# A change to a kernel

A Trainium2 kernel in Tile. Each change is traced through the code before it is run; then its result is given, and at the end why.

## The inputs

From the reference program:

~~~python
D_MODEL = 1024
BATCH = 1
SEQ = 1024
DEPTH = 1
DEC_BATCH = 8
DEC_SEQ = 4
PAST_LEN = 256
PAGE_SIZE = 128
SB_HEADS = 8
SB_HEAD_DIM = D_MODEL // 16
SB_DIM = SB_HEADS * SB_HEAD_DIM
SB_Q_BLOCK = 128
SB_BIAS_LO = -7.0
SB_BIAS_HI = -5.0
GDN_HEADS = 4
GDN_HEAD_DIM = D_MODEL // 8
GDN_DIM = GDN_HEADS * GDN_HEAD_DIM
CONV_WIDTH = 4
CONV_DIM = 3 * GDN_DIM
GDN_CHUNK = 64
D_FF = 4 * D_MODEL
NORM_EPS = 1e-6
L2_EPS = 1e-6
IN_SPLITS = (SB_DIM, SB_DIM, SB_DIM, CONV_DIM, GDN_DIM, GDN_HEADS, GDN_HEADS, D_MODEL, D_MODEL)
IN_DIM = sum(IN_SPLITS)
kernel_name = "stickbreak_gdn_parallel_hybrid_step"
F32 = jnp.float32
~~~

The reference program's inputs, by name, type and shape:

~~~text
x_prompt: float32 [1, 1024, 1024]
x_sample: float32 [8, 4, 1024]
cache_k: float32 [1, 20, 128, 8, 64]
cache_v: float32 [1, 20, 128, 8, 64]
page_table: int32 [8, 2]
state_conv: float32 [1, 8, 3, 1536]
state_ssm: float32 [1, 8, 4, 128, 128]
norm_mix_w: float32 [1, 1024]
w_in: float32 [1, 1024, 5640]
sb_bias: float32 [1, 8]
conv_w: float32 [1, 4, 1536]
a_log: float32 [1, 4]
dt_bias: float32 [1, 4]
gdn_norm_w: float32 [1, 128]
w_pa: float32 [1, 512, 1024]
w_pb: float32 [1, 512, 1024]
w_o: float32 [1, 1024, 1024]
norm_mlp_w: float32 [1, 1024]
w_up: float32 [1, 1024, 4096]
w_down: float32 [1, 4096, 1024]
norm_final_w: float32 [1024]
~~~

## The kernel

This version passes the check below. Parts that the changes do not touch are left out, as marked.

~~~python
from contextlib import ExitStack
import concourse.bass as bass
import concourse.tile as tile
from concourse import mybir
from concourse.masks import make_identity
from concourse._compat import with_exitstack
F32 = mybir.dt.float32
F32R = mybir.dt.float32r
I32 = mybir.dt.int32
I64 = mybir.dt.int64
AF = mybir.ActivationFunctionType
ALU = mybir.AluOpType
AX = mybir.AxisListType
PSUM = bass.MemoryType.PSUM
DRAM = bass.MemoryType.DRAM
P = 128
D = 1024
NP = 1024
NS = 32
T = NP + NS
NSEQ = 8
NQ = 4
CH = [(0, 384), (384, 384), (768, 288)]
CX = [(0, 256), (256, 256), (512, 256), (768, 288)]
KT = D // P
FF = 4096
NH = 8
HD = 64
GH = 4
NC = NP // P
EPS = 1e-6
L2_EPS = 1e-6
@with_exitstack
def hybrid_step(ctx, tc, x_prompt, x_sample, cache_k, cache_v, page_table, state_conv, state_ssm,
# ... lines 35 to 39 left out
    V, S_, G, PE, SY = nc.vector, nc.scalar, nc.gpsimd, nc.tensor, nc.sync
    def pool(name, bufs=1, stack=ctx, side=None, space=None):
        kw = {} if space is None else {"space": space}
        if side is not None:
            kw["side"] = side
        return stack.enter_context(tc.tile_pool(name=name, bufs=bufs, reuse_waits="tile", **kw))
# ... lines 46 to 50 left out
    dr = ctx.enter_context(tc.tile_pool(name="dr", bufs=1, space=DRAM))
# ... lines 52 to 55 left out
    def dtile(name, f=False):
        if f:
            return psf.tile([P, 512], F32, tag="f", name=name)
        return psd.tile([P, 512], F32, tag="d", name=name)
    def gtile(name):
        return psg.tile([P, 512], F32, tag="g", name=name)
    def ttile(name):
        return pst.tile([P, 512], F32, tag="t", name=name)
# ... lines 64 to 67 left out
    nrow = sp.tile([8, P], F32, name="nrow", bufs=1)
    SY.dma_start(nrow, norm_mix_w.rearrange("o (k p) -> (o k) p", p=P))
    vrow = sp.tile([P, P], F32, name="vrow", bufs=1)
# ... lines 71 to 76 left out
    for t in range(9):
        xn = sp.tile([P, D], F32, tag="xn", name=f"xn{t}", bufs=9)
# ... lines 79 to 81 left out
    ident = cst.tile([P, P], F32, name="ident")
    make_identity(nc, ident)
    ones = cst.tile([P, P], F32, name="ones")
    V.memset(ones, 1.0)
    powc = cst.tile([P, 2], F32, name="powc")
    V.memset(powc[:, 0:1], -0.5)
    V.memset(powc[:, 1:2], 0.5)
    def tr(out, in_, k=P):
        PE.transpose(out, in_, ident[:k, :k])
    def rpow(out, in_, which, n):
        G.tensor_tensor(out, in_, powc[: out.shape[0], which:which + 1].to_broadcast([out.shape[0], n]), op=ALU.pow)
    wq = [None]
    def load_w(src, name, wp=wpool):
        st = wp.tile([P, 8, P], F32, tag="wst", name=f"ws_{name}", bufs=1)
# ... lines 96 to 98 left out
        hi = wp.tile([P, 8, P], F32R, tag="wh", name=f"wh_{name}")
        lo = wp.tile([P, 8, P], F32R, tag="wl", name=f"wl_{name}")
# ... lines 101 to 107 left out
    def dense(pt, wh, wl, xh, xl, n):
        nk = len(wh)
        for k in range(nk):
            PE.matmul(pt[:, :n], lhsT=wh[k], rhs=xh[k], start=(k == 0), stop=False)
            PE.matmul(pt[:, :n], lhsT=wh[k], rhs=xl[k], start=False, stop=False)
            PE.matmul(pt[:, :n], lhsT=wl[k], rhs=xh[k], start=False, stop=(k == nk - 1))
    def spill(name):
        if dbg is not None and name in dbg:
            return dbg[name]
        return dr.tile([KT, P, T], F32, name=name)
    xT_d, o_d, x1_d = spill("xT_d"), spill("o_d"), spill("x1_d")
    gA_d, gB_d = spill("gA_d"), spill("gB_d")
    z_d = dr.tile([GH, P, NP], F32, name="z_d")
    q_d = dr.tile([4, P, NP], F32, name="q_d")
    k_d = dr.tile([4, P, NP], F32, name="k_d")
    v_d = dr.tile([4, P, NC, P], F32, name="v_d")
    cg_d = dr.tile([GH, NC, P], F32, name="cg_d")
    ms_d = dr.tile([GH, 4, NC, 32, 32], F32, name="ms_d")
    tv_d = dr.tile([GH, 4, NC, 32, 32], F32, name="tv_d")
    nps = gtile("nps")
    tr(nps[:, :8], nrow, 8)
    nmw = cst.tile([P, 8], F32, name="nmw")
# ... lines 130 to 132 left out
    vec = cst.tile([P, P], F32, name="vec")
    V.tensor_copy(vec, vps[:, :P])
    mlw = vec[:, 8:16]
    def cwv(j, i):
        c = 16 + 12 * j + i
        return vec[:, c:c + 1]
    gnw = vec[:, 64:65]
    R = keep.tile([P, T], F32, name="R")
    rstd = cst.tile([P, 9], F32, name="rstd")
    sst_ = cst.tile([P, 9], F32, name="sst_")
    us = keep.tile([P, 12, NSEQ, 7], F32, name="us")
    cvs = keep.tile([P, 12, 27], F32, name="cvs")
    zs = keep.tile([P, GH, NS], F32, name="zs")
    gsm = keep.tile([NS, 1, GH], F32, name="gsm")
    bsm = keep.tile([NS, 1, GH], F32, name="bsm")
    qsT = keep.tile([P, 4, NS], F32, name="qsT")
    ksT = keep.tile([P, 4, NS], F32, name="ksT")
    vsT = keep.tile([P, 4, NS], F32, name="vsT")
    m84 = keep.tile([P, 8], F32, name="m84")
    blk = keep.tile([P, 32, 4], F32, name="blk")
    lblk = keep.tile([P, P], F32, name="lblk")
    ublk = keep.tile([P, P], F32, name="ublk")
# ... lines 155 to 159 left out
    for c in (3, 2, 1, 0):
        xhc[c] = xp.tile([P, KT, CX[c][1]], F32R, name=f"xh{c}")
        xlc[c] = xp.tile([P, KT, CX[c][1]], F32R, name=f"xl{c}")
# ... lines 163 to 165 left out
    def token_sum(t):
        n = P if t < 8 else NS
        junk = sp.tile([P, D], F32, tag="junk", name=f"junk{t}", bufs=1)
        S_.activation(junk[:n], xns[t][:n], AF.Square, accum_out=sst_[:n, t:t + 1])
        V.tensor_scalar(sst_[:n, t:t + 1], sst_[:n, t:t + 1], 1.0 / D, EPS, op0=ALU.mult, op1=ALU.add)
    def finish_r(t):
        n = P if t < 8 else NS
        rpow(rstd[:n, t:t + 1], sst_[:n, t:t + 1], 0, 1)
        dg = sp.tile([P, P], F32, tag="dg", name=f"dg{t}")
        V.tensor_scalar(dg[:n, :n], ident[:n, :n], rstd[:n, t:t + 1], None, op0=ALU.mult)
        prb = gtile(f"prb{t}")
        PE.matmul(prb[:, :n], lhsT=ones[:n, :], rhs=dg[:n, :n], start=True, stop=True)
        V.tensor_copy(R[:, t * P:t * P + n], prb[:, :n])
    for t in range(9):
# ... lines 180 to 182 left out
        xw = sp.tile([P, KT, P], F32, tag="xw", name=f"xw{t}")
        xs = sp.tile([P, KT, P], F32, tag="xs", name=f"xs{t}")
# ... lines 185 to 206 left out
    scp = sp.tile([24, 1536], F32, name="scp", bufs=1)
# ... lines 208 to 212 left out
    sctx.close()
    def proj(jobs, f=False, wp=wpool, ws=None):
        if ws is None:
            ws = [load_w(winv[:, :, col:col + P], name, wp) for col, name, _ in jobs]
        for c, (o, n) in enumerate(CX):
            for (wh, wl), (_, name, evac) in zip(ws, jobs):
                pt = dtile(f"pd_{name}_{c}", f)
                dense(pt, [wh[:, k] for k in range(KT)], [wl[:, k] for k in range(KT)],
                      [xhc[c][:, k] for k in range(KT)], [xlc[c][:, k] for k in range(KT)], n)
                evac(c, o, n, pt)
    gw = pool("gw", stack=gctx, side="right")
    gk = pool("gk", stack=gctx, side="right")
    lmask = gk.tile([P, P], F32, name="lmask")
# ... lines 226 to 228 left out
    sel4 = gk.tile([P, P], F32, name="sel4")
    idm = gk.tile([P, 32], F32, name="idm")
    V.tensor_reduce(idm, ident.rearrange("p (a i) -> p i a", i=32), axis=AX.X, op=ALU.add)
    V.tensor_copy(sel4.rearrange("p (a i) -> p a i", i=32), idm.unsqueeze(1).to_broadcast([P, 4, 32]))
    triu = gk.tile([P, P], F32, name="triu")
    V.memset(triu, 1.0)
    G.affine_select(triu, triu, pattern=[[1, P]], compare_op=ALU.is_ge, fill=0.0, base=0, channel_multiplier=-1)
    alr = cst.tile([P, GH], F32, name="alr")
    dtr = cst.tile([P, GH], F32, name="dtr")
# ... lines 238 to 241 left out
    abn = gk.tile([P, NC, 8], F32, name="abn")
    abs_ = gk.tile([NS, 8], F32, name="abs_")
    gn = gk.tile([P, NC, GH], F32, name="gn")
    beta = gk.tile([P, NC, GH], F32, name="beta")
    cg = gk.tile([P, NC, GH], F32, name="cg")
    ecg = gk.tile([P, NC, GH], F32, name="ecg")
    ncg = gk.tile([P, NC, GH], F32, name="ncg")
    egl = gk.tile([P, NC, GH], F32, name="egl")
    egc = gk.tile([P, NC, GH], F32, name="egc")
    def gates(a_in, b_in, g_out, beta_out, shp, name):
        n = shp[0]
        xx = gk.tile(shp, F32, name=f"xx{name}")
        V.tensor_tensor(xx, a_in, dtr[:n].unsqueeze(1).to_broadcast(shp), op=ALU.add)
        ax = gk.tile(shp, F32, name=f"ax{name}")
        S_.activation(ax, xx, AF.Abs)
        S_.activation(ax, ax, AF.Exp, scale=-1.0)
        S_.activation(ax, ax, AF.Ln, bias=1.0)
        V.scalar_tensor_tensor(xx.rearrange("p a b -> p (a b)"), xx.rearrange("p a b -> p (a b)"), 0.0,
                               ax.rearrange("p a b -> p (a b)"), op0=ALU.max, op1=ALU.add)
        V.tensor_tensor(g_out, xx, alr[:n].unsqueeze(1).to_broadcast(shp), op=ALU.mult)
        S_.activation(beta_out, b_in, AF.Sigmoid)
    def decays():
        abT = gk.tile([8, NP], F32, tag="t32", name="abT")
        abT2 = gk.tile([8, NS], F32, name="abT2")
        wabr = gk.tile([P, KT, 8], F32, tag="ob", name="wabr")
        nc.scalar.dma_start(wabr, winv[:, :, 3584:3592])
        wab = gk.tile([P, KT, 40], F32R, tag="tv", name="wab")
# ... lines 269 to 271 left out
        for c, (o, n) in enumerate(CX):
# ... lines 273 to 276 left out
            ab2 = gk.tile([8, 384], F32, tag="x2", name=f"ab2{c}")
# ... lines 278 to 308 left out
        cgT = gk.tile([32, P], F32, tag="jk", name="cgT")
        V.tensor_copy(cgT, pct[0:32, 0:P])
        SY.dma_start(cg_d.rearrange("h c p -> c h p"), cgT)
    def conv_job(i, name):
        up = uc.tile([P, NP + 3], F32, tag="up", name=f"up{name}", bufs=2)
        V.memset(up[:, 0:3], 0.0)
        cv = uc.tile([P, NP], F32, tag="cv", name=f"cv{name}", bufs=3)
# ... lines 316 to 329 left out
    def z_job(h):
        z = zp.tile([P, T], F32, tag="zz", name=f"z{h}")
        def evac(c, o, n, pt):
            V.tensor_tensor(z[:, o:o + n], pt[:, :n], R[:, o:o + n], op=ALU.mult)
            if c == 3:
                S_.activation(z, z, AF.Silu)
                G.tensor_copy(zs[:, h, :], z[:, NP:T])
                SY.dma_start(z_d[h], z[:, 0:NP])
        return 3072 + h * P, f"z{h}", evac
    def tr8(src, name, mk=ttile):
        ts_ = []
        for hf in range(2):
            pt = mk(f"t8_{name}_{hf}")
            for c in range(4):
                tr(pt[:, c * P:(c + 1) * P], src[:, (hf * 4 + c) * P:(hf * 4 + c + 1) * P])
            ts_.append(pt)
        return ts_
    def c8(ap):
        return ap.rearrange("p (c f) -> p c f", f=P)
    def odd(ap):
        return ap.rearrange("p (a b f) -> p a b f", b=2, f=32)[:, :, 1, :]
    def gdn_head(h):
# ... lines 352 to 360 left out
        jk_ = gk.tile([P, P], F32, tag="jk", name=f"jk{h}")
        rs_ = gk.tile([P, 64], F32, tag="rs_", name=f"rs_{h}")
        for i, (src, tag) in enumerate(((kT, "ms"), (qT, "tv"))):
            sq = gk.tile([P, NP], F32, tag=tag, name=f"sq{i}{h}")
            S_.activation(sq, src, AF.Square)
            for hf in range(2):
                sqt = gk.tile([P, 512], F32, tag="x2", name=f"sqt{i}{h}{hf}")
# ... lines 368 to 372 left out
        kn = gk.tile([P, NP], F32, tag="kn", name=f"kn{h}")
        sk = gk.tile([P, NC], F32, tag="sk", name=f"sk{h}", bufs=2)
        rq2 = gk.tile([P, NC], F32, tag="rq2", name=f"rq2{h}", bufs=2)
# ... lines 376 to 381 left out
        rk2 = gk.tile([P, NC], F32, tag="rk2", name=f"rk2{h}", bufs=2)
        V.reciprocal(rk2, sk)
        rk = gk.tile([P, NC], F32, tag="rk", name=f"rk{h}", bufs=2)
        rpow(rk, rk2, 1, NC)
        s1 = gk.tile([P, NC], F32, tag="s1", name=f"s1{h}", bufs=2)
        s2 = gk.tile([P, NC], F32, tag="s2", name=f"s2{h}", bufs=2)
        s3 = gk.tile([P, NC], F32, tag="s3", name=f"s3{h}", bufs=2)
# ... lines 389 to 392 left out
        E1 = gk.tile([P, NP], F32, tag="E1", name=f"E1{h}", bufs=2)
        E2 = gk.tile([P, NP], F32, tag="E2", name=f"E2{h}", bufs=2)
# ... lines 395 to 418 left out
        M, AT = E1, E2
        ms = gk.tile([32, 32, 32], F32, tag="ms", name=f"ms{h}")
        tv = gk.tile([32, 32, 32], F32, tag="tv", name=f"tv{h}")
# ... lines 422 to 428 left out
        for k in range(31):
            nr = 31 - k
            ob = gk.tile([32, 256], F32, tag="ob", name=f"ob{h}_{k}")
# ... lines 432 to 436 left out
        t32 = gk.tile([P, NP], F32, tag="t32", name=f"t32{h}")
# ... lines 438 to 441 left out
        vb = gk.tile([P, NP], F32, tag="vb", name=f"vb{h}")
# ... lines 443 to 445 left out
        qe = gk.tile([P, NP], F32, tag="cgb", name=f"cgb{h}")
# ... lines 447 to 449 left out
        U = gk.tile([P, NP], F32, tag="U", name=f"U{h}")
        V.transpose(U, t32)
        nw = gk.tile([P, NP], F32, tag="nw", name=f"nw{h}")
        cs_ = [slice(c * P, (c + 1) * P) for c in range(NC)]
        ml = gk.tile([P, NC, P], F32, tag="ms", name=f"ml{h}")
        V.tensor_tensor(ml, c8(M), lmask.unsqueeze(1).to_broadcast([P, NC, P]), op=ALU.mult)
        xf = gk.tile([P, NP], F32, tag="tv", name=f"xf{h}")
# ... lines 457 to 465 left out
        tz = gk.tile([32, NC, 32], F32, tag="ob", name=f"tz{h}")
# ... lines 467 to 472 left out
        x2 = gk.tile([64, 512], F32, tag="x2", name=f"x2{h}")
# ... lines 474 to 479 left out
        for hf in range(2):
            hs = slice(hf * 512, (hf + 1) * 512)
            p5 = gtile(f"wt{h}_{hf}")
            for i in range(4):
                c = hf * 4 + i
                kb = gk.tile([P, P], F32, tag="kb", name=f"kb{h}_{c}", bufs=2)
# ... lines 486 to 489 left out
        f_ = gk.tile([P, NC], F32, tag="f_", name=f"f{h}", bufs=2)
        st = None
        for c in range(NC):
# ... lines 493 to 497 left out
            y2 = gk.tile([P, P], F32, tag="y2", name=f"y2{h}_{c}", bufs=2)
            V.tensor_scalar(y2, p6[:, 0:P], egc[:, c, h:h + 1], None, op0=ALU.mult)
            yv = gk.tile([P, P], F32, tag="yv", name=f"yv{h}_{c}", bufs=2)
# ... lines 501 to 503 left out
            sn = gk.tile([P, P], F32, tag="st", name=f"st{h}_{c}", bufs=2)
# ... lines 505 to 516 left out
        zl = gk.tile([P, NP], F32, tag="cgb", name=f"zl{h}")
# ... lines 518 to 544 left out
    ms8 = dk.tile([P, NSEQ, NSEQ, 4], F32, name="ms8")
# ... lines 546 to 548 left out
    sst = dk.tile([P, NSEQ, GH, P], F32, name="sst")
    for s in range(NSEQ):
        SY.dma_start(sst[:, s], state_ssm[0, s].rearrange("h k v -> k h v"))
    cs = dk.tile([P, 12, NS], F32, name="cs")
    csv = cs.rearrange("p i (s t) -> p i s t", s=8)
    ct = dk.tile([P, 12, NS], F32, name="ct")
# ... lines 555 to 562 left out
    for b in range(3):
# ... lines 564 to 566 left out
        cvo = dk.tile([27, 512], F32, tag="cvo", name=f"cvo{b}")
# ... lines 568 to 575 left out
    for i, src in enumerate((qd, kd, vd)):
        tr(ptn[:, i * P:(i + 1) * P], src)
    qkv = dk.tile([P, 3 * P], F32, name="dqkv")
    S_.activation(qkv, ptn[:, 0:3 * P], AF.Copy)
    knd = qkv[:, P:2 * P]
    sq2 = dk.tile([P, 2, P], F32, name="dsq2")
    V.tensor_tensor(sq2.rearrange("p a b -> p (a b)"), qkv[:, 0:2 * P], qkv[:, 0:2 * P], op=ALU.mult)
    dss = dk.tile([P, 2], F32, name="dss")
    V.tensor_reduce(dss, sq2, axis=AX.X, op=ALU.add)
    V.tensor_scalar(dss, dss, L2_EPS, None, op0=ALU.add)
    drq2 = dk.tile([P, 1], F32, name="drq2")
    V.tensor_scalar(drq2, dss[:, 0:1], float(P), None, op0=ALU.mult)
    V.reciprocal(drq2, drq2)
    drk2 = dk.tile([P, 1], F32, name="drk2")
    V.reciprocal(drk2, dss[:, 1:2])
    drk = dk.tile([P, 1], F32, name="drk")
    rpow(drk, drk2, 1, 1)
    dg_ = dk.tile([P, 1], F32, name="dg_")
    db_ = dk.tile([P, 1], F32, name="db_")
# ... lines 595 to 597 left out
    gb = dk.tile([P, P], F32, name="dgb")
# ... lines 599 to 604 left out
    dcg = dk.tile([P, 2], F32, name="dcg")
    V.tensor_copy(dcg, pcd[:, 160:162])
    egb = dk.tile([P, 32], F32, name="egb")
    S_.activation(egb, pcd[:, P:P + 32], AF.Exp)
    dE = dk.tile([P, P], F32, name="dE")
# ... lines 610 to 612 left out
    dE1 = dk.tile([P, P], F32, name="dE1")
    V.tensor_tensor(dE1, dE, lblk, op=ALU.mult)
    V.tensor_tensor(dE, dE, ublk, op=ALU.mult)
    decg = dk.tile([P, 1], F32, name="decg")
    S_.activation(decg, dcg[:, 0:1], AF.Exp)
    degc = dk.tile([P, 1], F32, name="degc")
    V.tensor_tensor(degc, dcg[:, 1:2], dcg[:, 0:1], op=ALU.subtract)
    S_.activation(degc, degc, AF.Exp)
    ds1 = dk.tile([P, 1], F32, name="ds1")
    ds2 = dk.tile([P, 1], F32, name="ds2")
    ds3 = dk.tile([P, 1], F32, name="ds3")
# ... lines 624 to 629 left out
    dM = dk.tile([P, P], F32, name="dM")
    V.scalar_tensor_tensor(dM, pkk[:, 0:P], ds2, dE1, op0=ALU.mult, op1=ALU.mult)
    dA = dk.tile([P, P], F32, name="dA")
# ... lines 633 to 635 left out
    dMT = dk.tile([P, P], F32, name="dMT")
    V.tensor_copy(dMT, pmt[:, 0:P])
    pks = gtile("dks")
    for i, i0 in enumerate((4, 0)):
        kz = dk.tile([P, GH, NSEQ, NS], F32, tag="big", name=f"kz{i}")
# ... lines 641 to 646 left out
    dr_ = dk.tile([P, P], F32, name="dr_")
    V.tensor_scalar(dr_, qkv[:, 2 * P:3 * P], ds1, None, op0=ALU.mult)
    V.scalar_tensor_tensor(dr_, pks[:, 0:P], ds3, dr_, op0=ALU.mult, op1=ALU.add)
    dqs = dk.tile([P, P], F32, name="dqs")
    V.tensor_scalar(dqs, pks[:, P:2 * P], decg, None, op0=ALU.mult)
    dy = dr_
    for it in range(3):
        py = gtile(f"dy{it}")
        PE.matmul(py[:, 0:P], lhsT=dMT, rhs=dy, start=True, stop=True)
        dy = dk.tile([P, P], F32, tag="dyt", name=f"dyt{it}", bufs=2)
# ... lines 657 to 659 left out
    don = dk.tile([P, P], F32, name="don")
    V.tensor_tensor(don, pod[:, 0:P], dqs, op=ALU.add)
    dj = dk.tile([P, P], F32, name="dj")
    df = dk.tile([P, 1], F32, name="df")
# ... lines 664 to 672 left out
    dot = dk.tile([P, GH, NS], F32, name="dot")
# ... lines 674 to 676 left out
    dkp = dk.tile([P, P], F32, name="dkp")
    V.tensor_scalar(dkp, knd, degc, None, op0=ALU.mult)
    vexp = dk.tile([P, NSEQ, P], F32, tag="big", name="vexp")
# ... lines 680 to 695 left out
    sbb = cst.tile([P, NH], F32, name="sbb")
    nc.scalar.dma_start(sbb, sb_bias.to_broadcast([P, NH]))
    for p in range(4):
        for nm, col, keep_s in (("q", 0, qsT), ("k", 512, ksT), ("v", 1024, vsT)):
            f = fk.tile([P, T], F32, tag="ft", name=f"{nm}f{p}", bufs=3)
            def ev(c, o, n, pt, f=f):
                with tc.high_priority():
                    V.tensor_tensor(f[:, o:o + n], pt[:, :n], R[:, o:o + n], op=ALU.mult)
# ... lines 704 to 707 left out
            if nm != "q":
                nt = fk.tile([P, NP], F32, tag="ft", name=f"nt{nm}{p}", bufs=3)
# ... lines 710 to 715 left out
    idx = bk.tile([P, 16], I32, name="idx")
    nc.scalar.dma_start(idx, page_table.rearrange("s g -> (s g)").unsqueeze(0).to_broadcast([P, 16]))
    rowi = bk.tile([P, 16], I32, name="rowi")
    G.iota(rowi, pattern=[[0, 16]], base=0, channel_multiplier=1)
    V.tensor_scalar(idx, idx, P, None, op0=ALU.mult)
# ... lines 721 to 723 left out
    brow = bk.tile([P, 1], F32, name="brow")
    t48 = bk.tile([P, 8], F32, name="t48")
    V.tensor_tensor(t48, sbb, m84, op=ALU.mult)
    V.tensor_reduce(brow, t48, axis=AX.X, op=ALU.add)
    mnew = bk.tile([P, 4], F32, name="mnew")
    V.tensor_reduce(mnew, lblk.rearrange("p (b t) -> p t b", t=4), axis=AX.X, op=ALU.add)
    m4 = bk.tile([P, 4], F32, name="m4")
    V.tensor_reduce(m4, ident.rearrange("p (b t) -> p t b", t=4), axis=AX.X, op=ALU.add)
    sgrp = bk.tile([P, 4], F32, name="sgrp")
# ... lines 733 to 735 left out
    sel = bk.tile([P, 4, 4], F32, name="sel")
# ... lines 737 to 739 left out
    for nm, srcT, pt, dst in (("k", ksT, pns[0], nk_sample), ("v", vsT, pns[1], nv_sample)):
        for p in range(4):
            tr(pt[0:NS, p * P:(p + 1) * P], srcT[:, p, :])
        t_ = bk.tile([NS, 512], F32, name=f"{nm}s_nat")
# ... lines 744 to 747 left out
    qbd = bk.tile([P, NSEQ, 4, 8, 4], F32, name="qbd")
# ... lines 749 to 753 left out
    osT = bk.tile([P, 4, NS], F32, name="osT")
    vgs = {}
    for g in range(2):
        psc = ttile(f"dsc{g}")
        kts = []
        for s4 in range(4):
            s = 4 * g + s4
            kg = bk.tile([P, 2, 512], F32, tag="kg", name=f"kg{s}", bufs=2)
            for pg in range(2):
                G.indirect_dma_start(kg[:, pg, :], None, ckf, bass.IndirectOffsetOnAxis(ap=idx[:, 2 * s + pg:2 * s + pg + 1], axis=0))
            kt = bk.tile([P, 4, 260], F32, tag="kts", name=f"kts{s}", bufs=6)
# ... lines 765 to 772 left out
        for s4 in range(4):
            s = 4 * g + s4
            vgs[s] = vk.tile([P, 2, 512], F32, tag="vg", name=f"vg{s}", bufs=4)
# ... lines 776 to 782 left out
        ds_ = bk.tile([P, n], F32, tag="ds", name=f"ds{g}", bufs=2)
        S_.activation(ds_, psc[:, 0:n], AF.Sigmoid, bias=brow, scale=HD ** -0.5)
        V.tensor_tensor(ds_[:, 256:260], ds_[:, 256:260], mnew, op=ALU.mult)
        da = bk.tile([P, n], F32, tag="da", name=f"da{g}")
        V.tensor_scalar(da, ds_, -1.0, 1.0, op0=ALU.mult, op1=ALU.add)
        dp = bk.tile([P, n], F32, tag="dp", name=f"dp{g}")
# ... lines 789 to 791 left out
        wx = bk.tile([P, 8, 4], F32, tag="wx", name=f"wx{g}")
# ... lines 793 to 799 left out
        dw = bk.tile([P, 2, P], F32, tag="dw", name=f"dw{g}")
        S_.activation(dw.rearrange("p a b -> p (a b)"), pw[:, 0:2 * P], AF.Copy)
        dwn = bk.tile([32, P], F32, tag="dwn", name=f"dwn{g}")
# ... lines 803 to 811 left out
        om = bk.tile([P, 8, HD], F32, tag="om", name=f"om{g}")
# ... lines 813 to 822 left out
    def attn_load(hh):
        p, a = hh // 2, hh % 2
        rs = slice(64 * a, 64 * a + 64)
        qs = ak.tile([P, NP], F32R, tag="qs", name=f"qs{hh}")
        kh = ak.tile([P, NP], F32R, tag="kh", name=f"kh{hh}")
        kl = ak.tile([P, NP], F32R, tag="kl", name=f"kl{hh}")
        def load2(src, name):
            t_ = ak.tile([P, NP], F32, tag="qd", name=f"{name}{hh}", bufs=1)
            for r in range(2):
                SY.dma_start(t_[64 * r:64 * r + 64], src[p, rs])
            return t_
# ... lines 834 to 840 left out
    def weights(hh, i, qs, kh, kl):
        n = P * (i + 1)
        qsl = slice(i * P, n)
        s = ak.tile([P, NP], F32, tag="s", name=f"s{hh}_{i}", bufs=6)
# ... lines 845 to 852 left out
        am = ak.tile([P, NP], F32, tag="am", name=f"am{hh}_{i}", bufs=2)
        G.tensor_scalar(am[:, :n], s[:, :n], -1.0, 1.0, op0=ALU.mult, op1=ALU.add)
        pr = ak.tile([P, NP], F32, tag="pr", name=f"pr{hh}_{i}")
# ... lines 856 to 859 left out
        wt = ak.tile([P, NP], F32, tag="wt", name=f"wt{hh}_{i}", bufs=2)
# ... lines 861 to 867 left out
    def load_v(p):
        vn = ak.tile([P, NC, P], F32, tag="vn", name=f"vn{p}", bufs=2)
        SY.dma_start(vn, v_d[p])
        return vn
    def attn_head(hh, vn):
# ... lines 873 to 875 left out
        oT = ak.tile([P, NC // 2, P], F32, tag="oT", name=f"oT{hh}")
# ... lines 877 to 905 left out
    for j in range(KT):
        for b, gd in ((0, gA_d), (1, gB_d)):
            last = j == KT - 1 and b == 1
            gt = R if last else fk.tile([P, T], F32, tag="ft", name=f"gt{b}_{j}", bufs=3)
            def ev(c, o, n, pt, gt=gt):
                with tc.high_priority():
                    V.tensor_tensor(gt[:, o:o + n], pt[:, :n], R[:, o:o + n], op=ALU.mult)
# ... lines 913 to 916 left out
    ofb0 = zp.tile([P, 4, 256], F32, tag="zz", name="ofb0")
# ... lines 918 to 921 left out
    oah3 = oa3.tile([P, T], F32R, name="oah3")
    oal3 = oa3.tile([P, T], F32R, name="oal3")
    tbp = pool("tbp", stack=tbctx)
    z2p = pool("z2p", stack=tbctx)
    ofs = oa3.tile([P, NS], F32, name="ofs")
# ... lines 927 to 932 left out
    def dense4(pt, w_, jj, xh_, xl_, n):
        cs_ = slice(jj * P, (jj + 1) * P)
        dense(pt, [w_[0][:, k, cs_] for k in range(4)], [w_[1][:, k, cs_] for k in range(4)], xh_, xl_, n)
    tbs = [tbp.tile([P, T], F32, name=f"tb{j}") for j in range(KT)]
# ... lines 937 to 939 left out
    def ob_tiles(c):
        obh[c] = obp.tile([P, 4, CX[c][1]], F32R, name=f"obh{c}")
        obl[c] = obp.tile([P, 4, CX[c][1]], F32R, name=f"obl{c}")
# ... lines 943 to 947 left out
    for c, (o, n) in enumerate(CX):
        if c == 0:
            continue
        for k in range(4):
            st = obp.tile([P, 288], F32, tag="of", name=f"ofb{c}{k}", bufs=3)
# ... lines 953 to 976 left out
    for k in range(2):
        st = (zp if k == 0 else z2p).tile([P, T], F32, tag="zz", name=f"ofa{k}")
# ... lines 979 to 991 left out
    for k in range(3):
        oh = oap.tile([P, T], F32R, name=f"oah{k}")
        ol = oap.tile([P, T], F32R, name=f"oal{k}")
        if k == 2:
            st = oap.tile([P, T], F32, name="ofa2")
# ... lines 997 to 1000 left out
        V.tensor_tensor(ol, st, oh.bitcast(F32), op=ALU.subtract)
# ... lines 1002 to 1004 left out
    for jp in range(4):
        wa = load_w(wpav[:, :, jp * 256:(jp + 1) * 256], f"pa{jp}")
        for jj in range(2):
            j = 2 * jp + jj
            mh = mp.tile([P, T], F32R, name=f"mh{j}")
            ml_ = mp.tile([P, T], F32R, name=f"ml{j}")
            ga = gap.tile([P, T], F32, tag="ga", name=f"ga{j}")
# ... lines 1012 to 1029 left out
    HN = T // 2
    QN = T // 4
# ... lines 1032 to 1043 left out
    h_d = dr.tile([FF // P, P, T], F32, name="h_d")
    NPL = 3
    hc_d = dr.tile([FF // P // 2 - NPL, 7, P, HN], F32, name="hc_d")
    def by_group(ap, g):
        return ap.rearrange("p (h g n) -> p g h n", h=2, g=2)[:, g]
    def split(src, hi, lo):
        S_.activation(hi, src, AF.Copy)
        V.tensor_tensor(lo, src, hi.bitcast(F32), op=ALU.subtract)
    def load_8(src, name):
        wh = wop.tile([P, 8, P], F32R, tag="wh", name=f"wh_{name}")
        wl = wop.tile([P, 8, P], F32R, tag="wl", name=f"wl_{name}")
        for q in range(2):
            qs_ = slice(4 * q, 4 * q + 4)
            st = wop.tile([P, 4, P], F32, tag="wst", name=f"ws_{name}{q}")
            SY.dma_start(st, src[:, qs_, :])
            with tc.high_priority():
                split(st, wh[:, qs_], wl[:, qs_])
        return [wh[:, k] for k in range(KT)], [wl[:, k] for k in range(KT)]
    sqa = [None, None]
    xks = {}
    def out_proj(g):
        sqa[g] = nrm.tile([P, 2, QN], F32, tag="sqa", name=f"sqa{g}")
        for j in range(KT):
            wh, wl = load_8(wov[:, :, j * P:(j + 1) * P], f"wo{g}{j}")
            xr = tp.tile([P, 2, QN], F32, tag="xr", name=f"xr{g}{j}", bufs=3)
# ... lines 1069 to 1078 left out
            if (g, kk) not in xks:
                xks[g, kk] = xkp.tile([P, 2, 2, 2, QN], F32, tag="xk", name=f"xk{g}{kk}")
# ... lines 1081 to 1083 left out
            else:
                sq = tp.tile([P, 2, QN], F32, tag="sq", name=f"sq{g}{j}")
                S_.activation(sq, xr, AF.Square)
                V.tensor_tensor(sqa[g], sqa[g], sq, op=ALU.add)
    TN = QN // 3
    Xh, Xl = [[None] * 8, [None] * 8], [[None] * 8, [None] * 8]
    def blocks(g):
        for i in range(8 - g):
            Xh[g][i] = xg[g].tile([P, 4, QN], F32R, name=f"Xh{g}{i}")
            Xl[g][i] = xg[g].tile([P, 4, QN], F32R, name=f"Xl{g}{i}")
    def norm(g):
# ... lines 1095 to 1098 left out
        rs2 = nrm.tile([P, 6], F32, name=f"rs2{g}")
        R2 = nrm.tile([P, 2, QN], F32, tag="R2", name=f"R2{g}")
        with tc.high_priority():
            V.tensor_scalar(rs2[:TN], pss[:TN, 0:6], 1.0 / D, EPS, op0=ALU.mult, op1=ALU.add)
            rpow(rs2[:TN], rs2[:TN], 0, 6)
            for h in range(2):
                prb = gtile(f"pr2{g}{h}")
                for i in range(3):
                    dg = nrm.tile([P, TN], F32, tag="dg2", name=f"dg2{g}{h}{i}", bufs=2)
# ... lines 1108 to 1110 left out
        for kk in range(2):
# ... lines 1112 to 1116 left out
            x11, x12, x21, x22 = xk[:, :, 0, 0], xk[:, :, 0, 1], xk[:, :, 1, 0], xk[:, :, 1, 1]
            def put(i, src):
                ks_ = slice(2 * kk, 2 * kk + 2)
                split(src, Xh[g][i][:, ks_], Xl[g][i][:, ks_])
# ... lines 1121 to 1133 left out
    NF = FF // P // 2
    mk4 = [lambda n_: dtile(n_), lambda n_: dtile(n_, True), gtile, ttile]
    bank = [0]
    def next_bank(name):
        bank[0] += 1
        return mk4[bank[0] % 4](name)
    def up_plain(f, g):
        wh, wl = load_8(wuv[:, :, f * P:(f + 1) * P], f"up{f}")
        t = up_.tile([P, 7, QN], F32, tag="t", name=f"tp{f}{g}")[:, 0:2]
        for h, (i, ii) in enumerate(((0, 1), (7, 6))):
            pt = next_bank(f"pu{f}{g}_{h}")
            dense(pt, wh, wl, [Xh[g][i][:, k] for k in range(4)] + [Xh[g][ii][:, k] for k in range(4)],
                  [Xl[g][i][:, k] for k in range(4)] + [Xl[g][ii][:, k] for k in range(4)], QN)
            S_.activation(t[:, h], pt[:, :QN], AF.Relu)
        S_.activation(t, t, AF.Square)
        SY.dma_start(by_group(h_d[f], g), t)
    def up_weights(f):
        a = wop.tile([P, 8, P], F32, tag="wh", name=f"ua{f}")
        b = wop.tile([P, 8, P], F32, tag="wl", name=f"ub{f}")
        SY.dma_start(a, wuv[:, :, f * P:(f + 1) * P])
        SY.dma_start(b, wuv[:, :, (f + NF) * P:(f + NF + 1) * P])
        s1 = u7b.tile([P, 4, P], F32, tag="us1", name=f"us1{f}")
        out = []
        def put(src):
            i = len(out)
            up = u7b if i < 3 else u7a
            hi = up.tile([P, 4, P], F32R, tag=f"uh{i}", name=f"uh{f}_{i}")
            lo = up.tile([P, 4, P], F32R, tag=f"ul{i}", name=f"ul{f}_{i}")
            split(src, hi, lo)
            out.append(([hi[:, k] for k in range(4)], [lo[:, k] for k in range(4)]))
        a11, a12, a21, a22 = a[:, 0:4], a[:, 4:8], b[:, 0:4], b[:, 4:8]
        put(a11)
        put(a12)
        V.tensor_tensor(s1, a21, a22, op=ALU.add)
        V.tensor_tensor(a21, a11, a21, op=ALU.subtract)
        V.tensor_tensor(a11, s1, a11, op=ALU.subtract)
        put(a11)
        put(a21)
        put(s1)
        put(a22)
        V.tensor_tensor(a12, a12, a11, op=ALU.subtract)
        put(a12)
        return out
    def up_products(w7, f, g):
# ... lines 1178 to 1183 left out
        t = up_.tile([P, 7, QN], F32, tag="t", name=f"t{f}{g}")
        u1, u2 = t[:, 2], t[:, 5]
        S_.activation(u1, p1, AF.Copy)
        with tc.high_priority():
            V.tensor_tensor(t[:, 0], p2, u1, op=ALU.add)
            V.tensor_tensor(u1, p6, u1, op=ALU.add)
# ... lines 1190 to 1195 left out
        for r in range(2):
            S_.activation(rows[r], rows[r], AF.Relu)
            S_.activation(rows[r], rows[r], AF.Square)
            if f < NPL:
                SY.dma_start(by_group(h_d[f + NF * r], g), rows[r])
        if f >= NPL:
            V.tensor_tensor(t[:, 4], t[:, 3], t[:, 0], op=ALU.subtract)
            V.tensor_tensor(t[:, 3], t[:, 6], t[:, 3], op=ALU.subtract)
            V.tensor_tensor(t[:, 2], t[:, 6], t[:, 4], op=ALU.subtract)
            V.tensor_tensor(t[:, 5], t[:, 2], t[:, 1], op=ALU.subtract)
            SY.dma_start(hc_d[f - NPL, :, :, g * QN:(g + 1) * QN].rearrange("i p n -> p i n"), t)
    out_proj(0)
    blocks(0)
# ... lines 1209 to 1211 left out
    mctx.close()
    uctx = ExitStack()
    xg[1] = pool("xg1", stack=xg_ctx[1], side="right")
    blocks(1)
    up_ = pool("up_", 2, stack=uctx, side="right")
    u7b = pool("u7b", stack=uctx, side="right")
    norm(1)
    for f in range(NPL):
        up_plain(f, 0)
        up_plain(f + NF, 0)
    kxctx.close()
    u7a = pool("u7a", stack=uctx)
    for f in range(NPL, NF):
        w7 = up_weights(f)
        for g in range(2):
            up_products(w7, f, g)
        if f < 2 * NPL:
            up_products(up_weights(f - NPL), f - NPL, 1)
    uctx.close()
    xg_ctx[1].close()
    woctx.close()
    xg_ctx[0].close()
    nctx.close()
    fctx, mxctx, rwctx = ExitStack(), ExitStack(), ExitStack()
    h2 = pool("h2", 12, stack=fctx)
    w2 = pool("w2", 8, stack=fctx)
    fp = pool("fp", stack=fctx)
    acp = pool("acp", stack=mxctx)
    rw = pool("rw", 5, stack=rwctx, side="right")
    wdf = w_down[0].rearrange("(f p) n -> f p n", p=P)
    HJ = KT // 2
    HD2 = D // 2
    def split2(tl):
        S_.activation(tl[:, 0], tl[:, 1].bitcast(F32), AF.Copy)
        V.tensor_tensor(tl[:, 1], tl[:, 1].bitcast(F32), tl[:, 0].bitcast(F32), op=ALU.subtract)
    def load_h(src, name):
        tl = h2.tile([P, 2, HN], F32R, tag="h", name=name)
        SY.dma_start(tl[:, 1].bitcast(F32), src)
        split2(tl)
        return tl
    PARTS = {"a11": (0, 0), "a21": (0, 1), "a22": (1, 1), "a12": (1, 0)}
    def load_part(q, f, nm):
        r, c = PARTS[nm]
        return SY.dma_start(q[nm], wdf[f + NF * r, :, c * HD2:(c + 1) * HD2])
    def quarters(f):
        return {nm: rw.tile([P, HD2], F32, tag=nm, name=f"{nm}_{f}") for nm in ("a11", "a21", "s1", "a22", "a12")}
    def weight_part(q, f, i):
        if i == 1:
            V.tensor_tensor(q["s1"], q["a21"], q["a22"], op=ALU.add)
        elif i == 2:
            V.tensor_tensor(q["a21"], q["a11"], q["a21"], op=ALU.subtract)
            V.tensor_tensor(q["a11"], q["s1"], q["a11"], op=ALU.subtract)
        elif i == 3:
            V.tensor_tensor(q["a12"], q["a12"], q["a11"], op=ALU.subtract)
        src = q[("a11", "a12", "a11", "a21", "s1", "a22", "a12")[i]]
        tl = w2.tile([P, 2, HD2], F32R, tag="w", name=f"w{f}_{i}")
        S_.activation(tl[:, 0], src, AF.Copy)
        V.tensor_tensor(tl[:, 1], src, tl[:, 0].bitcast(F32), op=ALU.subtract)
        return tl
    ys = [None] * KT
    acc = {}
    def half(ap, h):
        return ap[:, h * HN:(h + 1) * HN]
    def targets(i, j):
        if i == 1:
            return half(ys[j], 0)
        if i == 6:
            return half(ys[j], 1)
        if i == 5:
            return half(ys[j + HJ], 0)
        return acc[i, j]
    def combine(i, j):
        def add(out, x):
            V.tensor_tensor(out, out, x, op=ALU.add)
        if i == 1:
            add(half(ys[j], 0), acc[0, j])
        elif i == 2:
            add(acc[2, j], acc[0, j])
        elif i == 3:
            add(acc[3, j], acc[2, j])
            add(half(ys[j + HJ], 0), acc[3, j])
            add(half(ys[j + HJ], 1), acc[3, j])
        elif i == 4:
            add(half(ys[j + HJ], 1), acc[4, j])
            add(acc[2, j], acc[4, j])
            add(half(ys[j], 1), acc[2, j])
    groups = [list(range(3, 7)), list(range(7, 11)), list(range(11, 16))]
    for gi, fs in enumerate(groups):
        qs2 = [quarters(f) for f in fs]
        for q, f in zip(qs2, fs):
            mark = load_part(q, f, "a11")
        for i in range(7):
            with tc.issue_after(mark.ins):
                hs = [load_h(hc_d[f - NPL, i], f"hc{f}_{i}") for f in fs]
            if i == 0:
                for nm in ("a21", "a22", "a12"):
                    for q, f in zip(qs2, fs):
                        mk_ = load_part(q, f, nm)
                    if nm == "a22" and gi == 0:
                        mark = mk_
            ws = [weight_part(q, f, i) for q, f in zip(qs2, fs)]
            if gi == 0 and i == 1:
                for j in range(KT):
                    ys[j] = fp.tile([P, T], F32, name=f"y{j}")
                    SY.dma_start(ys[j], x1_d[j])
            for j in range(HJ):
                if gi == 0 and i in (0, 2, 3, 4):
                    acc[i, j] = acp.tile([P, HN], F32, name=f"acc{i}_{j}")
                cs_ = slice(j * P, (j + 1) * P)
                for n in range(2):
                    ns_ = slice(n * QN, (n + 1) * QN)
                    pt = next_bank(f"pw{gi}{i}_{j}{n}")
                    dense(pt, [w[:, 0, cs_] for w in ws], [w[:, 1, cs_] for w in ws], [h[:, 0, ns_] for h in hs],
                          [h[:, 1, ns_] for h in hs], QN)
                    dst = targets(i, j)[:, ns_]
                    with tc.high_priority():
                        if gi == 0 and i in (0, 2, 3, 4):
                            S_.activation(dst, pt[:, :QN], AF.Copy)
                        elif i == 5:
                            V.tensor_tensor(dst, dst, pt[:, :QN], op=ALU.subtract)
                        else:
                            V.tensor_tensor(dst, pt[:, :QN], dst, op=ALU.add)
                if gi == len(groups) - 1:
                    combine(i, j)
    mxctx.close()
    rwctx.close()
    wlp = pool("wlp", stack=fctx, side="right")
    lp = pool("lp", 3, stack=fctx)
    fl = list(range(NPL)) + list(range(NF, NF + NPL))
    wd = [wlp.tile([P, 2, D], F32R, name=f"wd{f}") for f in fl]
    hid = [[], []]
    for c in range(2):
        for i, f in enumerate(fl):
            cs_ = slice(c * HD2, (c + 1) * HD2)
            st = wlp.tile([P, HD2], F32, tag="wst", name=f"wds{f}_{c}", bufs=3)
            SY.dma_start(st, wdf[f, :, cs_])
            S_.activation(wd[i][:, 0, cs_], st, AF.Copy)
            V.tensor_tensor(wd[i][:, 1, cs_], st, wd[i][:, 0, cs_].bitcast(F32), op=ALU.subtract)
            if c == 0:
                hid[0].append(load_h(half(h_d[f], 0), f"hp{f}_0"))
    hid[1] = [load_h(half(h_d[f], 1), f"hp{f}_1") for f in fl]
    sa = lp.tile([P, T], F32, name="sa", bufs=1)
    sl = lp.tile([P, T], F32, name="sl", bufs=1)
    stages = [[0, 1], [2, 3], [4, 5], [6, 7, 8]]
    bk2 = [lambda n_: dtile(n_), lambda n_: dtile(n_, True)]
    for c, tiles in enumerate(stages):
        o, o2 = c * QN, c % 2 * QN
        for j in range(KT):
            cs_ = slice(j * P, (j + 1) * P)
            pt = bk2[j % 2](f"pv{c}_{j}")
            hs = hid[c // 2]
            dense(pt, [w[:, 0, cs_] for w in wd], [w[:, 1, cs_] for w in wd], [h[:, 0, o2:o2 + QN] for h in hs],
                  [h[:, 1, o2:o2 + QN] for h in hs], QN)
            yv_ = ys[j][:, o:o + QN]
            with tc.high_priority():
                V.tensor_tensor(yv_, pt[:, :QN], yv_, op=ALU.add)
            if j == 0:
                S_.activation(sa[:, o:o + QN], yv_, AF.Square)
            else:
                sb_ = lp.tile([P, QN], F32, tag="sb", name=f"sb{c}_{j}") if j < KT - 1 else sl[:, o:o + QN]
                S_.activation(sb_, yv_, AF.Square)
                if j < KT - 1:
                    V.tensor_tensor(sa[:, o:o + QN], sa[:, o:o + QN], sb_, op=ALU.add)
            S_.activation(yv_, yv_, AF.Copy, scale=vec[:, 65 + j:66 + j])
        pf = bk2[0](f"pf{c}")
        fr = lp.tile([P, 3], F32, tag="fr", name=f"fr{c}", bufs=2)
        V.memset(fr, 1.0)
        m = len(tiles)
        for i, t in enumerate(tiles):
            n = P if t < 8 else NS
            PE.matmul(pf[:n, i:i + 1], lhsT=sa[:, t * P:t * P + n], rhs=ones[:, 0:1], start=True, stop=False)
            PE.matmul(pf[:n, i:i + 1], lhsT=sl[:, t * P:t * P + n], rhs=ones[:, 0:1], start=False, stop=True)
# ... lines 1384 to 1387 left out
        for i, t in enumerate(tiles):
            n = P if t < 8 else NS
            fo = lp.tile([P, D], F32, tag="fo", name=f"fo{t}")
            for hf in range(2):
                pt = (gtile, ttile)[hf](f"fin{t}_{hf}") if i < 2 else dtile(f"fin{t}_{hf}", hf == 1)
                for j in range(4):
                    tr(pt[:n, j * P:(j + 1) * P], ys[4 * hf + j][:, t * P:t * P + n])
                if hf == 0:
                    S_.activation(fo[:n, 0:512], pt[:n], AF.Copy, scale=fr[:n, i:i + 1])
                else:
                    V.tensor_scalar(fo[:n, 512:1024], pt[:n], fr[:n, i:i + 1], None, op0=ALU.mult)
            SY.dma_start(y_prompt[0, t * P:t * P + P, :] if t < 8 else y_sample.rearrange("s t d -> (s t) d"), fo[:n])
    fctx.close()
_INS = ['x_prompt', 'x_sample', 'cache_k', 'cache_v', 'page_table', 'state_conv', 'state_ssm', 'norm_mix_w', 'w_in',
        'sb_bias', 'conv_w', 'a_log', 'dt_bias', 'gdn_norm_w', 'w_pa', 'w_pb', 'w_o', 'norm_mlp_w', 'w_up', 'w_down',
        'norm_final_w']
_OUTS = [(1, 1024, 1024), (8, 4, 1024), (1, 1, 8, 128, 8, 64), (1, 1, 8, 128, 8, 64), (1, 8, 4, 8, 64), (1, 8, 4, 8, 64),
         (1, 1, 3, 1536), (1, 8, 3, 1536), (1, 1, 4, 128, 128), (1, 8, 4, 128, 128)]
def kernel(**inputs):
    import numpy as _np
    import concourse.bacc as _bacc
    from concourse.bass_utils import run_bass_kernel_spmd as _run
    nc = _bacc.Bacc("TRN2", target_bir_lowering=False, num_devices=1)
    arrays, args = {}, []
    for name in _INS:
        a = _np.ascontiguousarray(inputs[name])
        arrays[f"in_{name}_dram"] = a
        args.append(nc.dram_tensor(f"in_{name}_dram", a.shape, mybir.dt.from_np(a.dtype), kind="ExternalInput").ap())
    for i, shape in enumerate(_OUTS):
        args.append(nc.dram_tensor(f"out_{i}_dram", shape, F32, kind="ExternalOutput").ap())
    with tile.TileContext(nc, schedule_with_timeline_sim=True) as tc:
        hybrid_step(tc, *args)
    r = _run(nc, [arrays], core_ids=[0])
    return tuple(r.results[0][f"out_{i}_dram"] for i in range(len(_OUTS)))
~~~

## The check

Each version is built for the chip and then run in the instruction-level simulator with its race detector on. The run must end, and the outputs must be finite and agree with the reference within bounds. A version can fail by a data race, a semaphore race, a deadlock, NaN or inf, wrong values, a read of memory that it has not written, or a refusal by the build. The simulator fills memory that was never written with NaN and refuses most reads of bytes that still belong to an earlier tile. Tile gives a tile its slot at its first write; tiles of one tag take their slots in the order in which the code first writes them, while other ready work may be reordered; a deadlock over slots is found when the kernel is built. The race detector takes semaphore waits and drains, with what follows from them, as order. Queue order serves between TensorE's matmuls and transposes, except in the row-tile case below; on another engine it does not order a compute instruction's write after an earlier compute instruction's read, whatever the distance. It also counts as data races, when nothing orders them, two engines on one PSUM bank and 32-partition quadrant, reads included; two matmuls from different row tiles of one tiling mode into one bank and quadrant; and two Pool instructions in which different Q7 cores both read or both write the same 16 partitions, the cores being counted from each operand's start partition. A wait on an engine's compute instruction covers its earlier compute instructions. Most reads of SBUF or PSUM bytes last written under another tensor's name are refused, padding included.

## Change 1, to the kernel above

~~~diff
--- before.py
+++ after.py
@@ -1241,24 +1241,24 @@
     wdf = w_down[0].rearrange("(f p) n -> f p n", p=P)
     HJ = KT // 2
     HD2 = D // 2
+    hq = [None]
     def split2(tl):
         S_.activation(tl[:, 0], tl[:, 1].bitcast(F32), AF.Copy)
         V.tensor_tensor(tl[:, 1], tl[:, 1].bitcast(F32), tl[:, 0].bitcast(F32), op=ALU.subtract)
     def load_h(src, name):
         tl = h2.tile([P, 2, HN], F32R, tag="h", name=name)
-        SY.dma_start(tl[:, 1].bitcast(F32), src)
+        hq[0] = SY.dma_start(tl[:, 1].bitcast(F32), src)
         split2(tl)
         return tl
-    PARTS = {"a11": (0, 0), "a21": (0, 1), "a22": (1, 1), "a12": (1, 0)}
+    PARTS = {"a11": (0, 0), "a12": (1, 0), "a21": (0, 1), "a22": (1, 1)}
     def load_part(q, f, nm):
         r, c = PARTS[nm]
         return SY.dma_start(q[nm], wdf[f + NF * r, :, c * HD2:(c + 1) * HD2])
     def quarters(f):
         return {nm: rw.tile([P, HD2], F32, tag=nm, name=f"{nm}_{f}") for nm in ("a11", "a21", "s1", "a22", "a12")}
     def weight_part(q, f, i):
-        if i == 1:
+        if i == 2:
             V.tensor_tensor(q["s1"], q["a21"], q["a22"], op=ALU.add)
-        elif i == 2:
             V.tensor_tensor(q["a21"], q["a11"], q["a21"], op=ALU.subtract)
             V.tensor_tensor(q["a11"], q["s1"], q["a11"], op=ALU.subtract)
         elif i == 3:
@@ -1295,25 +1295,37 @@
             add(half(ys[j + HJ], 1), acc[4, j])
             add(acc[2, j], acc[4, j])
             add(half(ys[j], 1), acc[2, j])
+    YLOAD = {1: (0, 0), 3: (HJ, 0), 4: (0, 1), 6: (HJ, 1)}
+    last_q = [None]
+    def queued(load):
+        with ExitStack() as st:
+            if last_q[0] is not None:
+                st.enter_context(tc.issue_after(last_q[0].ins))
+            r = load()
+        last_q[0] = hq[0] if isinstance(r, bass.AP) or not hasattr(r, "ins") else r
+        return r
     groups = [list(range(3, 7)), list(range(7, 11)), list(range(11, 16))]
     for gi, fs in enumerate(groups):
         qs2 = [quarters(f) for f in fs]
-        for q, f in zip(qs2, fs):
-            mark = load_part(q, f, "a11")
+        if gi:
+            for q, f in zip(qs2, fs):
+                for nm in PARTS:
+                    load_part(q, f, nm)
         for i in range(7):
-            with tc.issue_after(mark.ins):
-                hs = [load_h(hc_d[f - NPL, i], f"hc{f}_{i}") for f in fs]
-            if i == 0:
-                for nm in ("a21", "a22", "a12"):
-                    for q, f in zip(qs2, fs):
-                        mk_ = load_part(q, f, nm)
-                    if nm == "a22" and gi == 0:
-                        mark = mk_
+            hs, ws = [None] * len(fs), [None] * len(fs)
+            for n, (q, f) in enumerate(zip(qs2, fs)):
+                if gi == 0 and i < 3:
+                    for nm in (("a11",), ("a12",), ("a21", "a22"))[i]:
+                        queued(lambda: load_part(q, f, nm))
+            for n, f in enumerate(fs):
+                hs[n] = queued(lambda: load_h(hc_d[f - NPL, i], f"hc{f}_{i}")) if gi == 0 else load_h(hc_d[f - NPL, i], f"hc{f}_{i}")
             ws = [weight_part(q, f, i) for q, f in zip(qs2, fs)]
-            if gi == 0 and i == 1:
-                for j in range(KT):
-                    ys[j] = fp.tile([P, T], F32, name=f"y{j}")
-                    SY.dma_start(ys[j], x1_d[j])
+            if gi == 0 and i == 0:
+                ys[:] = [fp.tile([P, T], F32, name=f"y{j}") for j in range(KT)]
+            if gi == 0 and i in YLOAD:
+                j0, h = YLOAD[i]
+                for j in range(j0, j0 + HJ):
+                    queued(lambda: SY.dma_start(half(ys[j], h), half(x1_d[j], h)))
             for j in range(HJ):
                 if gi == 0 and i in (0, 2, 3, 4):
                     acc[i, j] = acp.tile([P, HN], F32, name=f"acc{i}_{j}")
~~~

### Trace

1. The hunks, in the diff's order:
   - `hq = [None]` is added, and `load_h` stores its DMA handle there. Same tile (tag "h", 12 slots), same bytes.
   - `PARTS` is reordered to a11, a12, a21, a22 with the same values.
   - `weight_part`: the `s1` add moves from i=1 to i=2, ahead of the a21 and a11 updates.
   - `YLOAD`, `last_q` and `queued` are added: a chain of `tc.issue_after` edges on the SP queue.
   - Group loop: for gi>0 all four parts are loaded up front. For gi=0 a11 goes at i=0, a12 at i=1, a21 and a22 at i=2, each before that trip's h loads. `mark` goes.
   - `ys` tiles are created at gi=0, i=0 and loaded in halves at i=1, 3, 4 and 6 (528 columns each).

2. Does each weight part arrive before its reader at gi=0? The sources are `("a11", "a12", "a11", "a21", "s1", "a22", "a12")[i]`. Trip 0 reads a11, loaded at i=0. Trip 1 reads a12, loaded at i=1, and with the `s1` add moved away reads neither a21 nor a22. Trip 2 reads a21, a22 and a11, and `(("a11",), ("a12",), ("a21", "a22"))[i]` loads the missing two at i=2, traced before `ws = [weight_part(...)]`. The tuple is indexed only under `i < 3`, so trips 3 to 6 cannot overrun it.

3. Are the values of trips 2 to 6 unchanged? At i=2 the order is s1 = a21+a22, a21 = a11−a21, a11 = s1−a11. Before, s1 was formed at i=1 from the same untouched a21 and a22. Trip 3's source is the new a21 and its `a12 -= a11` uses the new a11, after trip 1 has read the old a12. Trip 4 reads s1, trip 5 a22, trip 6 the updated a12. The seven operands match the old ones. For groups 1 and 2, `for nm in PARTS` loads all four before trip 0, and every `PARTS` value equals its old value under the same key.

4. Do the lambdas catch the wrong loop variables? `queued` calls `r = load()` before returning, so `q`, `f`, `nm`, `i`, `j` and `h` hold the current trip's values. The lambda's late binding never comes into play. `n` is reused by the later `for n in range(2)`, after its last use as index. `hs` is filled for every n in both branches, so no `None` reaches `dense`.

5. What does `last_q` hold? `load_part` returns the DMA handle, whose `.ins` the old code used through `mark.ins`. The `ys` load returns the same kind. `load_h` returns a tile, so the test is meant to choose `hq[0]`, which that very call has just set. If the tile is an AP the first clause takes it; if not, a tile lacking `ins` takes the second. In either case `.ins` belongs to the SP DMA. The edge covers only instructions on that engine, so `split2` on ScalarE and VectorE is not chained.

6. Does every `ys` half get loaded before use? The sizes are T=1056, HN=528, HJ=4.
   - i=1 loads `ys[0..3]` half 0; target 1 is `half(ys[j], 0)` at that same trip, and the load is traced before the j loop of matmuls and adds.
   - i=3 loads `ys[4..7]` half 0; target 5 uses it at i=5.
   - i=4 loads `ys[0..3]` half 1; target 6 uses it at i=6.
   - i=6 loads `ys[4..7]` half 1; no target names it, and its first reader is `combine` at i=3 of group 2.
   
   The four entries cover 8 tiles by 2 halves exactly once. `half(x1_d[j], h)` takes columns 0..527 or 528..1055 of a 1056-column row, matching the destination. No column is left as NaN for the final stage.

7. Can a late half load overwrite an accumulated half, or race with it? At i=4 the DMA writes columns 528..1055 of `ys[0..3]`, while trip 1's adds touched 0..527. At i=6 it writes the upper half of `ys[4..7]` while trip 5's subtracts touched the lower. The bytes are disjoint, and each half's later reader is a tracked read after write, for which Tile supplies the semaphore. The Trainium skill says that a DMA's data has landed only at its full semaphore count; waiting on that is Tile's job here, since the new edges are NoSync and replace no data wait.

8. Does creating `ys` at i=0 change slots? Each tile has its own name, in the same form as `wd` and `tbs`, which are also made in comprehensions. The slot comes at the first write, now the half-0 load. Eight tiles in `fp` as before, so no space grows. `ys[:] =` changes the list in place, and `targets` and `combine` see the tiles.

9. Can the SP chain deadlock with the 12 h slots at gi=0? The chain is a11×4, h×4 (slots 0-3); a12×4, h×4 (4-7), y×4; a21 and a22 ×4, h×4 (8-11); then trip 3's h×4, needing trip 0's matmuls finished. Trip 0 needs a11 and its h tiles, both ahead in the chain. Trip 4's h loads need trip 1: a12, h and y half 0 are all ahead. Trip 5's need trip 2: a21, a22, h, ahead. Trip 6's need trip 3, whose weights need nothing new. The y loads of trips 3, 4 and 6 wait on no later chain member. Every wait points backwards.

10. The w2 slots: 8, with 4 per trip at gi=0. Trip 2's weights wait for trip 0's matmuls. None of these waits for a DMA later than those listed. PSUM evacuation of trips 0, 2, 3 and 4 writes `acc` and needs no y; trip 1's needs y half 0, ahead of a21 in the chain.

11. Do the up-front loads of groups 1 and 2 close a cycle on the 5-slot `rw` tags? f=7 takes the fifth slot of each tag. f=8's a11 waits for group 0's a11, last read at trip 3; its a12 waits for trip 6's split. Trip 6 needs h tiles of group 0 only, which tag order places before group 1's h tiles. Group 1's h loads for trip 0 wait on group 0's trip 4 matmuls, which need none of group 1's parts. For group 2, 5 parts per tag over 5 slots: the last waits for group 1's f=10, whose trips need only group 1's h tiles, again first in tag order. Could a part load blocking on SP stand before an h load it needs? Tile orders by priority, and group 0's loads are traced earlier; every release awaited belongs to earlier-traced work, so an acyclic order exists. The loss of `mark` removes only NoSync edges.

12. Engine legality: the new operations are the same SP DMAs with half-width slices, 528 contiguous fp32 per partition over 128 partitions. No PSUM operand or bank rotation changes; `next_bank` is called as often and in the same order.

13. Weighing: weight algebra, part arrival, coverage of `ys` and slot waits all close. The riskiest new access is the add into `half(ys[j], 0)` at gi=0, i=1 after a split load, closed by `YLOAD` entry `1: (0, 0)` being queued before that trip's matmuls. The remaining doubt is the scheduler under the longer chain, which shows no backward edge. The forecast is that the version passes.

Verdict before the run: it passes the check (chance of passing: 86 in 100).

### Result

The version passed the check.

## Why change 1 passed

A near version read memory that it had not written, or went out of bounds:

~~~text
RuntimeError: Attempt to read data for sbuf tensor a21_3_16787 (id: 1646) accessed memory that's potentially conflicting with
  - Xl14_12542 (line 1093, id: 1301)
~~~

From that version to this one:

~~~diff
--- before.py
+++ after.py
@@ -1258,7 +1258,6 @@
         return {nm: rw.tile([P, HD2], F32, tag=nm, name=f"{nm}_{f}") for nm in ("a11", "a21", "s1", "a22", "a12")}
     def weight_part(q, f, i):
-        if i == 1:
+        if i == 2:
             V.tensor_tensor(q["s1"], q["a21"], q["a22"], op=ALU.add)
-        elif i == 2:
             V.tensor_tensor(q["a21"], q["a11"], q["a21"], op=ALU.subtract)
             V.tensor_tensor(q["a11"], q["s1"], q["a11"], op=ALU.subtract)
~~~

The change delays `a21` and `a22`: at gi=0, `(("a11",), ("a12",), ("a21", "a22"))[i]` loads them only at i=2, where the kernel before the change traced them at i=0. Their first reader, `V.tensor_tensor(q["s1"], q["a21"], q["a22"], op=ALU.add)`, therefore has to move from i=1 to i=2, and `if i == 2:` does that. The loads are traced above `ws = [weight_part(...)]` in the same trip, so Tile sees a read after a write and supplies the wait.

The near version differs only here: it keeps the add under `if i == 1:`. There the code puts the read of `a21_3` before any DMA that writes it. The message reports that read as touching bytes "potentially conflicting with" `Xl14_12542`, an earlier tile's bytes. The deciding rule, from the stated check and this message, is that the bytes of a tile must be written under its own name before most reads of them, this add's included.

The old kernel could keep the add at i=1 because its a21 and a22 loads stood under `if i == 0:`. The values survive the move: trip 1 reads only a12, and the add still precedes the updates of a21 and a11.

On a chip. No chip run of this version is shown, and a pass in the simulator leaves that open.

The trace in hindsight. Step 2 decided it: trip 1, with the add moved, "reads neither a21 nor a22", and trip 2 loads both before reading them; step 3 closes the values. Step 13 names the `ys` add as riskiest, while the near version failed at the a21 read that step 2 closes.

Step 11 is false twice. "Trip 6 needs h tiles of group 0 only": it also adds into `half(ys[j], 1)`, loaded at i=4. "whose trips need only group 1's h tiles": they also need the parts of f=7 to 10. Both extra needs are traced earlier, so its conclusion stands. Its "Tile orders by priority" argument rests partly on a guess about the schedule; the pass settles that this build found no deadlock, and that `queued` handles the type returned by `load_h`.

To carry over. When a load is moved to a later loop trip, list every reader of that tile by trip and check that the first one is still traced after the load, moving it too where it is not.
